# A change to a kernel

A Trainium2 kernel in Tile. Each change is traced through the code before it is run; then its result is given, and at the end why.

## The inputs

From the reference program:

~~~python
D_MODEL = 1024
BATCH = 1
SEQ = 256
DEPTH = 1
GRID_W = 64
N_Q_HEADS = 16
N_KV_HEADS = 4
HEAD_DIM = 64
ROPE_THETA = 10000.0
Q_BLOCK = 128
SSD_EXPAND = 2
D_INNER = SSD_EXPAND * D_MODEL
SSD_HEAD_DIM = 64
N_SSD_HEADS = D_INNER // SSD_HEAD_DIM
N_SSD_GROUPS = 4
D_STATE = 128
D_CONV = 5
CHUNK = 128
D_FF = 4 * D_MODEL
EPS = 1e-6
ATTN_Q_DIM = N_Q_HEADS * HEAD_DIM
ATTN_KV_DIM = N_KV_HEADS * HEAD_DIM
CONV_DIM = D_INNER + 2 * N_SSD_GROUPS * D_STATE
D_IN_PROJ = ATTN_Q_DIM + 2 * ATTN_KV_DIM + CONV_DIM + D_INNER + 2 * N_SSD_HEADS + 2 * D_MODEL
CHUNK_2 = 64
QBLK = 128
MIX_WIDTH = D_MODEL
DIFF_QK_DIM = 64
DIFF_V_DIM = 2 * DIFF_QK_DIM
DIFF_HEADS = (MIX_WIDTH // 2) // DIFF_V_DIM
SB_DIM = 64
SB_HEADS = (MIX_WIDTH // 2) // SB_DIM
NUM_BUCKETS = 32
MAX_DISTANCE = 128
D_FF_2 = ((8 * D_MODEL + 3 * 256 - 1) // (3 * 256)) * 256
DIFF_Q_COLS = DIFF_HEADS * 2 * DIFF_QK_DIM
DIFF_V_COLS = DIFF_HEADS * DIFF_V_DIM
SB_COLS = SB_HEADS * SB_DIM
def setup_inputs(seed=0):
    out = dict(first_inputs(seed))
    for name, value in second_inputs(seed + 1).items():
        if name != "x":
            out[name + "_2"] = value
    return out
def setup_inputs(seed=0):
    import zlib
    import numpy as np
    out = dict(_drawn_inputs(seed))
    spreads = {}
    factors = {'norm1_w': 8.0,
     'norm2_w': 5.201,
     'q_norm_w': 8.0,
     'k_norm_w': 8.0,
     'conv_b': 22.338,
     'ssd_D': 200.0,
     'ssd_norm_w': 25.11,
     'q_norm_w_2': 3.34,
     'k_norm_w_2': 3.428,
     'lambda_q1_2': 8.0,
     'lambda_k1_2': 6.873,
     'lambda_q2_2': 200.0,
     'diff_out_norm_w_2': 24.036,
     'lambda_k2_2': 64.0,
     'sb_out_norm_w_2': 26.501,
     'norm2_w_2': 8.0}
    for name, (base, spread) in spreads.items():
        noise = np.random.default_rng([zlib.crc32(name.encode()), seed]).standard_normal(out[name].shape)
        drawn = base * np.exp(spread * noise) if base else spread * noise
        out[name] = __import__('jax').numpy.asarray(drawn.astype(out[name].dtype))
    for name, factor in factors.items():
        out[name] = (out[name] * factor).astype(out[name].dtype)
    return out
~~~

## The kernel

This version passes the check below. Parts that the changes do not touch are left out, as marked.

~~~python
import math
from contextlib import ExitStack
import concourse.bass as bass
import concourse.tile as tile
from concourse import mybir
from concourse._compat import with_exitstack
F32 = mybir.dt.float32
FR = mybir.dt.float32r
AF = mybir.ActivationFunctionType
ALU = mybir.AluOpType
AX = mybir.AxisListType
PSUM = bass.MemoryType.PSUM
DRAM = bass.MemoryType.DRAM
P = 128
T = 256
D = 1024
KD = D // P
EPS = 1e-6
NEG = -(2.0 ** 100)
SUB = 1024
FFT = 32
FF2T = 22
GRID_C = 12288.0
LAMBDA_INIT = 0.8 - 0.6 * math.exp(-0.3 * 0)
MANUAL = None
AHEAD, FAR = 2, 5
ADA_ATT, ADA_SSD = range(2, 8), range(0, 16, 2)
STARTM = {mybir.EngineType.PE, mybir.EngineType.Activation}
WARM = (6, 8)
MODI = (0, 1, 2, 7)
VEC = {}
_n = 0
for _name, _w in (("n1", 8), ("n2", 8), ("bada", 48), ("convw", 120), ("convb", 24), ("dtb", 1), ("alog", 1),
                  ("dskip", 16), ("ssdn", 16), ("n1b", 8), ("n2b", 8), ("qn2", 1), ("kn2", 1), ("don", 1), ("son", 1)):
    VEC[_name] = (_n, _n + _w)
    _n += _w
NVEC = _n
ROW = {}
_n = 0
for _name, _w in (("wq", 64), ("wqs", 64), ("wk", 64), ("wks", 64), ("lam", 256)):
    ROW[_name] = (_n, _n + _w)
    _n += _w
NROW = _n
CON = {}
NCON = {}
for _g, _l in (("A", (("cos", 128), ("sin", 128))),
               ("B", (("mF", 128), ("mB", 128), ("cLT", 768), ("cR", 8))),
               ("D", (("ntri", 128), ("mS", 128), ("oneh", 512)))):
    _n = 0
    for _name, _w in _l:
        CON[_name] = (_g, _n, _n + _w)
        _n += _w
    NCON[_g] = _n
def stream_widths():
    w = [256, 768, 960] + [1024, 960] * (KD - 1)
    cols = {
        "xs": 9 * KD * P, "z": 16 * KD * P, "vkq": 3 * KD * 512, "ga": 8 * KD * P, "ao": 8 * KD * P,
        "gs": 8 * KD * P, "so": 8 * 16 * P, "wo": 8 * KD * P, "m1": FFT * KD * P, "m2": 8 * FFT * P,
        "in2": 24 * KD * P, "out2": 8 * KD * P, "gu": 2 * FF2T * KD * P, "dn": 8 * FF2T * P,
    }
    for c in cols.values():
        while c > 0:
            w.append(min(SUB, c))
            c -= w[-1]
    return w
WIDTHS = stream_widths()
NSTREAM = P * sum(WIDTHS)
class Stream:
    def __init__(self, nc, flat, pools, ahead=AHEAD, far=0):
        self.nc, self.flat = nc, flat
        self.stage_p, self.h_p, self.l_p = pools
        self.subs = []
        off = 0
        for w in WIDTHS:
            self.subs.append((off, w))
            off += P * w
        self.stage, self.ready = {}, {}
        self.nload = self.nsplit = 0
        self.cur, self.pos = -1, 0
        self.ahead, self.far = ahead, far
    def load(self, upto):
        while self.nload < min(len(self.subs), upto):
            i = self.nload
            off, n = self.subs[i]
            t = self.stage_p.tile([P, SUB], F32, tag="wst", name=f"wst{i}")
            self.nc.sync.dma_start(t[:, 0:n], self.flat[off:off + P * n].rearrange("(p c) -> p c", p=P))
            self.stage[i] = t
            self.nload += 1
    def split(self, upto):
        nc = self.nc
        while self.nsplit < min(len(self.subs), upto):
            i = self.nsplit
            self.load(i + 1)
            n = self.subs[i][1]
            t = self.stage.pop(i)
            wh = self.h_p.tile([P, SUB], FR, tag="wh", name=f"wh{i}")
            wl = self.l_p.tile([P, SUB], FR, tag="wl", name=f"wl{i}")
            nc.scalar.activation(wh[:, 0:n], t[:, 0:n], AF.Copy)
            nc.vector.tensor_tensor(wl[:, 0:n], t[:, 0:n], wh[:, 0:n].bitcast(F32), ALU.subtract)
            self.ready[i] = (wh, wl)
            self.nsplit += 1
    def next(self, cols):
        if self.cur < 0 or self.pos >= self.subs[self.cur][1]:
            self.ready.pop(self.cur, None)
            self.cur += 1
            self.pos = 0
            self.split(self.cur + 1 + self.ahead)
            self.load(self.cur + 1 + self.far)
        wh, wl = self.ready[self.cur]
        a = self.pos
        self.pos += cols
        assert self.pos <= self.subs[self.cur][1]
        return wh[:, a:a + cols], wl[:, a:a + cols]
class Gemm:
    def __init__(self, env, acts, m, evac, per=2, width=T):
        self.env, self.acts, self.m, self.evac, self.per, self.width = env, acts, m, evac, per, width
        self.i, self.ps, self.pend = 0, None, None
    def step(self):
        i, K, w = self.i, len(self.acts), self.width
        if i % self.per == 0:
            self.ps = self.env["bank"]()
        a = (i % self.per) * w
        for k in range(K):
            self.env["mm3"](self.ps[:, a:a + w], self.env["st"].next(P), self.acts[k], k == 0, k == K - 1)
        self.i += 1
        self.flush()
        if self.i % self.per == 0 or self.i == self.m:
            self.pend = (self.evac, i // self.per, self.ps)
        return self.i < self.m
    def flush(self):
        if self.pend is not None:
            f, j, ps = self.pend
            self.pend = None
            f(j, ps)
    def run(self, n=None, between=None):
        n = self.m - self.i if n is None else n
        for _ in range(n):
            self.step()
            if between is not None:
                between()
        if self.i == self.m:
            self.flush()
@with_exitstack
def build(ctx: ExitStack, tc: tile.TileContext, A, out, tap=None, upto=99):
    nc = tc.nc
    V, S, G, PE = nc.vector, nc.scalar, nc.gpsimd, nc.tensor
    if MANUAL:
        ctx.enter_context(tc.manual_schedule(engines=MANUAL))
    def taps(name, ap):
        if tap is not None and name in tap:
            nc.sync.dma_start(tap[name], ap)
    cp = ctx.enter_context(tc.tile_pool(name="cp", bufs=1))
    dr = ctx.enter_context(tc.tile_pool(name="dr", bufs=1, space=DRAM))
    stp = ctx.enter_context(tc.tile_pool(name="stp", bufs=5))
    whp = ctx.enter_context(tc.tile_pool(name="whp", bufs=4))
    wlp = ctx.enter_context(tc.tile_pool(name="wlp", bufs=4))
    fmp = ctx.enter_context(tc.tile_pool(name="fmp", bufs=44))
    wkp = ctx.enter_context(tc.tile_pool(name="wkp", bufs=8))
    wep = ctx.enter_context(tc.tile_pool(name="wep", bufs=2))
    smp = ctx.enter_context(tc.tile_pool(name="smp", bufs=12))
    psg = ctx.enter_context(tc.tile_pool(name="psg", bufs=2, space=PSUM))
    psm = ctx.enter_context(tc.tile_pool(name="psm", bufs=6, space=PSUM))
    uid = [0]
    def nm(p):
        uid[0] += 1
        return f"{p}{uid[0]}"
    def fm(dt=FR):
        return fmp.tile([P, 2, T], dt, tag="fm", name=nm("fm"))
    def wk():
        return wkp.tile([P, 512], F32, tag="wk", name=nm("wk"))
    def we():
        return wep.tile([P, 512], F32, tag="we", name=nm("we"))
    def sm(n=16):
        return smp.tile([P, 32], F32, tag="sm", name=nm("sm"))[:, 0:n]
    def gbank():
        return psg.tile([P, 512], F32, tag="g", name=nm("g"))
    def mbank():
        return psm.tile([P, 512], F32, tag="m", name=nm("m"))
    anyb = [0]
    def abank():
        anyb[0] += 1
        return gbank() if anyb[0] % 4 == 0 else mbank()
    def fl(t):
        return t.rearrange("p a t -> p (a t)")
    def b3(ap2, n, m):
        return ap2.unsqueeze(2).to_broadcast([P, n, m])
    def bc(ap, n):
        return ap.unsqueeze(1).to_broadcast([ap.shape[0], n, ap.shape[1]])
    st = Stream(nc, A["ws"], (stp, whp, wlp))
    def mm3(ps, x, y, first, last, **kw):
        (xh, xl), (yh, yl) = x, y
        PE.matmul(ps, xh, yh, start=first, stop=False, **kw)
        PE.matmul(ps, xh, yl, start=False, stop=False, **kw)
        PE.matmul(ps, xl, yh, start=False, stop=last, **kw)
    env_g = {"bank": gbank, "mm3": mm3, "st": st}
    env_a = {"bank": abank, "mm3": mm3, "st": st}
    def pairs(h, l, n):
        return [(h[k // 2][:, k % 2, :], l[k // 2][:, k % 2, :]) for k in range(n)]
    def split2(h_, l_, src):
        S.activation(h_, src, AF.Copy)
        V.tensor_tensor(l_, src, h_.bitcast(F32), ALU.subtract)
    def pin(ins):
        tc.keep_in_program_order(ins)
    def acts_set(name):
        pin(S.preload_act_table_set(name))
    crow = stp.tile([P, SUB], F32, tag="wst", name="crow")[0:1, :]
    nc.sync.dma_start(crow, A["c"])
    st0_c = ExitStack()
    st0 = st0_c.enter_context(tc.tile_pool(name="st0", bufs=7))
    xt_ = []
    for t in range(2):
        xt_.append(st0.tile([P, D], F32, tag="ada", name=f"xt{t}"))
        nc.sync.dma_start(xt_[t], A["x"][t])
    vec = cp.tile([P, NVEC], F32, name="vec")
    def vc(name, i=0, n=1):
        a = VEC[name][0]
        return vec[:, a + i:a + i + n]
    ones = cp.tile([P, P], F32, name="ones")
    V.memset(ones, 1.0)
    half = cp.tile([P, 32], F32, name="half")
    V.memset(half, -0.5)
    rt0 = cp.tile([P, 4], F32, name="rt0")
    ident = cp.tile([P, P], F32, name="ident")
    G.affine_select(ident, ones, pattern=[[1, P]], compare_op=ALU.is_equal, fill=0.0, base=0, channel_multiplier=-1)
    acts_set("silu_and_others")
    row = cp.tile([P, NROW], F32, name="row")
    con = {"A": cp.tile([P, NCON["A"]], F32, name="conA")}
    def rw(name):
        a, b = ROW[name]
        return row[:, a:b]
    def cn(name):
        g, a, b = CON[name]
        return con[g][:, a:b]
    modv = cp.tile([P, 48], F32, name="modv")
    cs = cp.tile([P, D], F32, name="cs")
    adat = {}
    def ada_load(m, pool=stp):
        adat[m] = pool.tile([P, D], F32, tag="wst" if pool is stp else "ada", name=f"ada{m}")
        nc.sync.dma_start(adat[m], A["ada"][m])
    def ada_go(m):
        t = adat.pop(m)
        V.scalar_tensor_tensor(t, t, 1.0, cs, ALU.mult, ALU.mult, accum_out=modv[:, m:m + 1])
    class Rstd:
        def __init__(self, n):
            self.n, self.acc, self.first = n, cp.tile([P, 512], F32, tag="acc", name=nm("acc")), True
        def add(self, x):
            if self.first:
                S.activation(self.acc, x, AF.Square)
            else:
                sq = we()
                S.activation(sq, x, AF.Square)
                G.tensor_tensor(self.acc, self.acc, sq, ALU.add)
            self.first = False
        def tokens(self, parts=None):
            pss = [mbank(), mbank()]
            parts = [self.acc] if parts is None else parts
            r = cp.tile([P, 2], F32, tag="rtok", bufs=2, name=nm("rtok"))
            for j, acc in enumerate(parts):
                for t in range(2):
                    for i in range(2):
                        PE.matmul(pss[t][:, 0:1], acc[:, i * T + t * P:i * T + (t + 1) * P], ones[:, 0:1],
                                  start=j == 0 and i == 0, stop=j == len(parts) - 1 and i == 1)
            for t in range(2):
                V.tensor_scalar(r[:, t:t + 1], pss[t][:, 0:1], 1.0 / self.n, EPS, ALU.mult, ALU.add)
            G.tensor_tensor(r, r, half[:, 0:2], ALU.pow)
            return r
        def finish(self, parts=None, r=None):
            r = self.tokens(parts) if r is None else r
            d = wk()[:, 0:T]
            ps = mbank()[:, 0:T]
            for t in range(2):
                V.tensor_scalar(d[:, t * P:(t + 1) * P], ident, r[:, t:t + 1], None, ALU.mult)
                PE.matmul(ps[:, t * P:(t + 1) * P], ones, d[:, t * P:(t + 1) * P], start=True, stop=True)
            o = cp.tile([P, T], F32, tag="rstd", bufs=2, name=nm("rstd"))
            S.activation(o, ps, AF.Copy)
            return o
    ada_load(0, st0)
    st.load(1)
    ada_load(1, st0)
    nc.sync.dma_start(vec, A["vec"])
    st.load(3)
    ada_load(2, st0)
    ada_load(3, st0)
    st.load(5)
    with tc.manual_schedule(engines=STARTM) if STARTM else ExitStack():
        warm = gbank()
        def warmup(n):
            for _ in range(n):
                PE.matmul(warm[:, 0:P], ones, ones, start=True, stop=True)
        warmup(WARM[0])
        psc = [mbank(), mbank()]
        for i in range(2):
            PE.matmul(psc[i], ones[0:1, :], crow[:, i * 512:(i + 1) * 512], start=True, stop=True)
        warmup(WARM[1])
        junk = [wk() for _ in range(4)]
        rt = cp.tile([P, 2], F32, name="rt")
        for i in range(2):
            S.activation(junk[i], xt_[0][:, i * 512:(i + 1) * 512], AF.Square, accum_out=rt0[:, i:i + 1])
        S.activation(cs[:, 0:512], psc[0], AF.Silu)
        S.activation(junk[2], xt_[1][:, 0:512], AF.Square, accum_out=rt0[:, 2:3])
        V.scalar_tensor_tensor(junk[3], xt_[1][:, 512:D], 1.0, xt_[1][:, 512:D], ALU.mult, ALU.mult, accum_out=rt0[:, 3:4])
        S.activation(cs[:, 512:D], psc[1], AF.Silu)
        V.tensor_tensor(rt, rt0[:, 0::2], rt0[:, 1::2], ALU.add)
        V.tensor_scalar(rt, rt, 1.0 / D, EPS, ALU.mult, ALU.add)
        G.tensor_tensor(rt, rt, half[:, 0:2], ALU.pow)
        ada_go(0)
        dg = wk()[:, 0:T]
        for t in range(2):
            V.tensor_scalar(dg[:, t * P:(t + 1) * P], ident, rt[:, t:t + 1], None, ALU.mult)
        st.split(1)
        ada_go(1)
        xr = [fm(F32) for _ in range(4)]
        pst = [mbank() for _ in range(4)]
        def turn(k):
            for i in range(2):
                for t in range(2):
                    c = 2 * k + i
                    PE.matmul(pst[k][:, i * T + t * P:i * T + (t + 1) * P], xt_[t][:, c * P:(c + 1) * P], dg[:, t * P:(t + 1) * P],
                              start=True, stop=True)
            S.activation(fl(xr[k]), pst[k], AF.Copy)
        shc = cp.tile([P, 8], F32, name="shc")
        g1c = cp.tile([P, 8], F32, name="g1c")
        b1s = cp.tile([P, 8], F32, name="b1s")
        G.tensor_scalar(b1s, vc("bada", 8, 8), 1.0, None, ALU.add)
        hh = [fm() for _ in range(4)]
        hl = [fm() for _ in range(4)]
        hk = pairs(hh, hl, 8)
        def modulate(k):
            sh, g_ = shc[:, k:k + 1], g1c[:, k:k + 1]
            G.tensor_scalar(sh, modv[:, 2 * k:2 * k + 1], vc("bada", k), None, ALU.add)
            G.tensor_scalar(g_, modv[:, 2 * k + 1:2 * k + 2], b1s[:, k:k + 1], vc("n1", k), ALU.add, ALU.mult)
            t = we()[:, 0:T]
            x_ = xr[k // 2][:, k % 2, :]
            S.activation(hk[k][0], x_, AF.Identity, bias=sh, scale=g_)
            S.activation(t, x_, AF.Identity, bias=sh, scale=g_)
            return lambda: V.tensor_tensor(hk[k][1], t, hk[k][0].bitcast(F32), ALU.subtract)
        turn(0)
        lo = modulate(0)
        st.split(2)
        lo()
        st.split(3)
        banks = [gbank() for _ in range(2)] + [mbank() for _ in range(6)]
        for k in range(KD):
            if k + 2 < KD:
                ada_load(2 * k + 4, st0)
                ada_load(2 * k + 5, st0)
                st.load(2 * k + 7)
            else:
                st.far = FAR
            for i in range(16):
                n = P if i < 15 else 64
                o = banks[i // 2][0:n, (i % 2) * T:(i % 2 + 1) * T]
                mm3(o, st.next(n), hk[k], k == 0 and i % 2 == 0, k == KD - 1, skip_group_check=True)
                if k == 0 and i in (1, 3, 5):
                    turn((i + 1) // 2)
                if k + 1 < KD and i == MODI[0]:
                    ada_go(2 * k + 2)
                if k + 1 < KD and i == MODI[1]:
                    ada_go(2 * k + 3)
                if k + 1 < KD and i == MODI[2]:
                    lo = modulate(k + 1)
                if k + 1 < KD and i == MODI[3]:
                    lo()
            if k == 3:
                nc.sync.dma_start(con["A"], A["conA"])
                nc.sync.dma_start(row, A["row"])
    st0_c.close()
    phB = ExitStack()
    bp = phB.enter_context(tc.tile_pool(name="phB", bufs=1))
    bp2 = phB.enter_context(tc.tile_pool(name="phB2", bufs=2))
    con["B"] = bp.tile([P, NCON["B"]], F32, name="conB")
    nc.sync.dma_start(con["B"], A["conB"])
    adan = [16, 16]
    def ada_step():
        if adan[0] < 48:
            ada_load(adan[0])
            adan[0] += 1
        if adan[1] < adan[0] - 1 or adan[0] == 48 and adan[1] < 48:
            ada_go(adan[1])
            adan[1] += 1
    def ada_upto(n):
        while adan[1] < n:
            ada_step()
    BC = [fm(F32) for _ in range(4)]
    XS = [fm(F32) for _ in range(8)]
    Z = [fm(F32) for _ in range(8)]
    def dest(m):
        return BC[m // 2][:, m % 2, :] if m < 8 else XS[(m - 8) // 2][:, (m - 8) % 2, :]
    def conv(m):
        ch = m + 16 if m < 8 else m - 8
        raw = dest(m)
        w = lambda i: vc("convw", 5 * ch + i)
        acc = wk()[:, 0:T]
        S.activation(acc, raw, AF.Copy, scale=w(2))
        for i in (0, 1, 3, 4):
            s = i - 2
            a, b = max(0, -s), T - max(0, s)
            V.scalar_tensor_tensor(acc[:, a:b], raw[:, a + s:b + s], w(i), acc[:, a:b], ALU.mult, ALU.add)
        return lambda: S.activation(raw, acc, AF.Silu, bias=vc("convb", ch))
    def evac_raw(ps, m, n):
        t = BC[m // 2] if m < 8 else XS[(m - 8) // 2]
        if n == 2:
            S.activation(fl(t), ps, AF.Copy)
        else:
            S.activation(t[:, m % 2, :], ps[:, 0:T], AF.Copy)
    todo, last = list(range(15)) + list(range(16, 24)) + [15], [None]
    def conv_step():
        f = last[0]
        last[0] = conv(todo.pop(0)) if todo else None
        if f:
            f()
    for b in range(8):
        evac_raw(banks[b], 2 * b, 2 if b < 7 else 1)
    dtv = cp.tile([64, T], F32, name="dtv")
    S.activation(dtv, banks[7][0:64, T:2 * T], AF.Identity, bias=vec[0:64, VEC["dtb"][0]:VEC["dtb"][1]])
    Gemm(env_g, hk, 9, lambda j, ps: evac_raw(ps, 16 + 2 * j if j < 4 else 15, 2 if j < 4 else 1)).run(between=conv_step)
    Gemm(env_g, hk, 16, lambda j, ps: S.activation(fl(Z[j]), ps, AF.Silu)).run(between=conv_step)
    while last[0]:
        conv_step()
# ... lines 420 to 426 left out
    H, F_, B_ = slice(0, 64), slice(0, 32), slice(32, 64)
    dA = [dr.tile([2, 32, 2, 384], FR, name=f"dA{q}") for q in range(2)]
    dL = [dr.tile([2, 2, 32, T], FR, name=f"dL{q}") for q in range(2)]
    def half2():
        t = fm(F32)
        return t[H, 0, :], t[H, 1, :]
    def decays():
# ... lines 434 to 465 left out
        for q in range(2):
            cum = fl(fm(F32))[H, 0:258].rearrange("p (c t) -> p c t", c=2)
            V.memset(cum[:, :, 0:1], 0.0)
            for c in range(2):
                V.tensor_tensor_scan(cum[:, c, 1:129], ones[H, :], a2[q][:, c * P:(c + 1) * P], 0.0, ALU.mult, ALU.add)
            l3 = lr[q].rearrange("p (c t) -> p c t", c=2)
            V.tensor_scalar(l3[F_], cum[F_, :, 1:129], 1.0, None, ALU.mult)
# ... lines 473 to 481 left out
            yield
            hi, lo, l2 = fl(fm())[H, 0:384], fl(fm())[H, 0:384], fm()
            split2(hi, lo, al_)
            for k, t in ((0, hi), (1, lo)):
                nc.gpsimd.dma_start(dA[q].rearrange("d h k c -> k (d h) c")[k], t)
            split2(l2[H, 0, :], l2[H, 1, :], lr[q])
# ... lines 488 to 494 left out
    mFr = bp.tile([P, 2, P], FR, name="mFr")
    idr = bp.tile([P, P], FR, name="idr")
    S.activation(idr, ident, AF.Copy)
    S.activation(mFr[:, 0, :], cn("mF"), AF.Copy)
    S.activation(mFr[:, 1, :], cn("mB"), AF.Copy)
    Rt = [bp.tile([P, 4, T], FR, name=f"R{i}") for i in range(2)]
    for i in range(2):
        V.tensor_copy(Rt[i], cn("cR")[:, 4 * i:4 * i + 4].unsqueeze(2).to_broadcast([P, 4, T]))
    LT = {}
    def load_R(g, half):
        for q in range(2):
            r0 = 32 if q == 0 else 96
            nc.gpsimd.dma_start(Rt[half][r0:r0 + 4], dL[q][:, :, 8 * g + 4 * half:8 * g + 4 * half + 4, :].rearrange("d k h c -> (d k) h c"))
    def load_LT(g):
        lt = bp2.tile([P, 2, 384], FR, tag="LT", name=f"LT{g}")
        S.activation(lt.rearrange("p d c -> p (d c)"), cn("cLT"), AF.Copy)
        for q in range(2):
            r0 = 64 * q
            nc.gpsimd.dma_start(lt[r0:r0 + 16], dA[q][:, 8 * g:8 * g + 8].rearrange("d h k c -> (h k) d c"))
        LT[g] = lt
    tabs = {}
    for q, sc in (("q", 0.125), ("k", 1.0)):
        c_, s_ = cp.tile([P, 2, 64], F32, name=f"c{q}"), cp.tile([P, 2, 64], F32, name=f"s{q}")
        V.scalar_tensor_tensor(c_, cn("cos").rearrange("p (t d) -> p t d", t=2), sc, bc(rw("w" + q), 2), ALU.mult, ALU.mult)
        V.scalar_tensor_tensor(s_, cn("sin").rearrange("p (t d) -> p t d", t=2), sc, bc(rw("w" + q + "s"), 2), ALU.mult, ALU.mult)
        tabs[q] = (c_, s_)
    def gemm_tm(pss, k0=0, k1=KD):
        for k in range(k0, k1):
            w = st.next(512)
            for t in range(2):
                mm3(pss[t], (hk[k][0][:, t * P:(t + 1) * P], hk[k][1][:, t * P:(t + 1) * P]), w, k == 0, k == KD - 1)
    def head_rstd(pss, nh, d, post=None, r=None):
        ss = sm(2 * nh)
# ... lines 528 to 556 left out
    rq = [cp.tile([P, 16], F32, name=f"rq{i}") for i in range(2)]
# ... lines 558 to 571 left out
    def q_stats(pss, half):
        head_rstd(pss, 8, 64, r=rq[half])
    def q_trans(pss, half):
        o = [rope(pss[t], 8, t, "q") for t in range(2)]
        def go():
            for i in range(2):
                qps = gbank()
                for t in range(2):
                    for a in range(2):
                        c = 2 * i + a
                        PE.transpose(qps[:, a * T + t * P:a * T + (t + 1) * P], o[t][:, c * P:(c + 1) * P], ident)
                S.activation(fl(qT[2 * half + i]), qps, AF.Copy)
        return go
# ... lines 585 to 590 left out
    for t in range(2):
        for g in range(2):
            PE.transpose(kps[:, g * T + t * P:g * T + (t + 1) * P], ko[t][:, g * P:(g + 1) * P], ident)
    S.activation(fl(kT), kps, AF.Copy)
    q_stats(ps0, 0)
# ... lines 596 to 598 left out
    GA = [fm(F32) for _ in range(4)]
# ... lines 600 to 607 left out
    def at_scores(pi):
        gp = pi // 4
        pss = [mbank(), mbank()]
        for t in range(2):
            for par in range(2):
                o = 64 * par
                PE.matmul(pss[par][:, t * T:(t + 1) * T], qT[pi // 2][o:o + 64, pi % 2, t * P:(t + 1) * P], kT[o:o + 64, gp, :],
                          start=True, stop=True)
        res = []
        for par in range(2):
# ... lines 618 to 620 left out
            nmx = sm(2)
            V.tensor_reduce(nmx, ps.rearrange("p (a k) -> p a k", a=2), AX.X, ALU.max, negate=True)
            V.tensor_tensor(nmx, nmx, r2, ALU.mult)
            p_ = wk()
# ... lines 625 to 630 left out
    def at_diag(res):
        d_ = wk()
        for par in range(2):
            rs = sm(2)
            V.reciprocal(rs, res[par][1])
            for t in range(2):
                V.tensor_scalar(d_[:, (2 * par + t) * P:(2 * par + t + 1) * P], ident, rs[:, t:t + 1], None, ALU.mult)
        return d_
    def at_turn(res, d_):
        PT = []
        for par in range(2):
            pp = mbank()
            for t in range(2):
                for kt in range(2):
                    PE.matmul(pp[:, kt * T + t * P:kt * T + (t + 1) * P], res[par][0][:, t * T + kt * P:t * T + (kt + 1) * P],
                              d_[:, (2 * par + t) * P:(2 * par + t + 1) * P], start=True, stop=True)
            w = wk()
            if par == 0:
# ... lines 649 to 653 left out
    def at_values(pi, PT):
        po = mbank()[:, 0:T]
        for kt in range(2):
            for par in range(2):
                g = 2 * (pi // 4) + par
                PE.matmul(po[64 * par:64 * par + 64, :], Vt[:, kt, g * 64:(g + 1) * 64], PT[par][:, kt * T:(kt + 1) * T],
                          start=kt == 0, stop=kt == 1, skip_group_check=True)
        split2(ah[pi // 2][:, pi % 2, :], al[pi // 2][:, pi % 2, :], po)
    sc = {0: at_scores(0)}
# ... lines 663 to 683 left out
    CB = []
    for g in range(4):
        ps = mbank()
        for s_ in range(2):
            PE.matmul(ps[:, s_ * T:(s_ + 1) * T], BC[g // 2][:, g % 2, s_ * P:(s_ + 1) * P], BC[2 + g // 2][:, g % 2, :],
                      start=True, stop=True)
        t = fm(F32)
        S.activation(fl(t), ps, AF.Copy)
# ... lines 692 to 698 left out
    GS = [fm(F32) for _ in range(4)]
# ... lines 700 to 703 left out
    def ssd_decay(j):
# ... lines 705 to 707 left out
        def ex(o, d, a, lc, mask):
            PE.matmul(o, lt[:, d, a:a + P], R[:, hs, lc * P:(lc + 1) * P], start=True, stop=not mask)
            if mask:
                PE.matmul(o, idr, mFr[:, d, :].unsqueeze(1).to_broadcast([P, 2, P]), start=False, stop=True)
        pa, pb, pc = mbank(), mbank(), mbank()
        pa3 = pa.rearrange("p (h l) -> p h l", h=2)
        pb3 = pb.rearrange("p (h l) -> p h l", h=2)
        pc4 = pc.rearrange("p (h x l) -> p h x l", h=2, x=2)
        ex(pa3[:, :, 0:P], 0, 0, 0, True)
        ex(pa3[:, :, P:T], 0, T, 1, False)
        ex(pc4[:, :, 0, :], 1, 0, 0, True)
        ex(pc4[:, :, 1, :], 0, P, 1, True)
        ex(pb3[:, :, P:T], 1, P, 1, True)
        ex(pb3[:, :, 0:P], 1, T, 0, False)
        M = bp2.tile([P, 2, 2, T], F32, tag="M", name=f"M{j}")
# ... lines 723 to 728 left out
        for s_ in range(2):
            PE.transpose(pt[:, s_ * P:(s_ + 1) * P], xs[:, s_ * P:(s_ + 1) * P], ident)
        xt = wk()[:, 0:T]
        S.activation(xt, pt, AF.Copy)
# ... lines 733 to 736 left out
    def ssd_out(j, M, xt):
        py = mbank()[:, 0:T]
        for s_ in range(2):
            for q in range(2):
                PE.matmul(py[64 * q:64 * q + 64, :], xt[:, s_ * P + 64 * q:s_ * P + 64 * q + 64], M[:, q, s_, :],
                          start=s_ == 0, stop=s_ == 1, skip_group_check=True)
        def post():
            xs = XS[j // 2][:, j % 2, :]
            if j % 2 == 0:
                ypair.append(wk())
            y = ypair[-1][:, (j % 2) * T:(j % 2 + 1) * T]
            V.scalar_tensor_tensor(y, xs, vc("dskip", j), py, ALU.mult, ALU.add)
            V.tensor_tensor(y, y, Z[j // 2][:, j % 2, :], ALU.mult)
            h_, l_ = yh[j // 2][:, j % 2, :], yl[j // 2][:, j % 2, :]
            S.activation(h_, y, AF.Copy, scale=vc("ssdn", j))
            V.scalar_tensor_tensor(l_, y, vc("ssdn", j), h_.bitcast(F32), ALU.mult, ALU.subtract)
            if j % 2 == 1:
                rs_ssd.add(ypair[-1])
        return post
    cur, post = ssd_decay(0), None
    for j in range(16):
        if j % 4 == 1 and j < 12:
            load_LT(j // 4 + 1)
        if j % 2 == 1 and j // 2 + 2 < 8:
            n = j // 2 + 2
            load_R(n // 2, n % 2)
# ... lines 763 to 775 left out
    def ev_so(j, ps):
        t = we()
        V.tensor_tensor(t, ps, fl(GS[j]), ALU.mult)
        V.tensor_tensor(t, t, fl(GA[j]), ALU.add)
        split2(fl(mh[j]), fl(ml[j]), t)
# ... lines 781 to 790 left out
    md = cp.tile([P, 4, 8], F32, name="md")
    phC = ExitStack()
    cp3 = phC.enter_context(tc.tile_pool(name="phC", bufs=1))
    xgh = cp3.tile([P, 8, T + 2], FR, name="xgh")
    xgl = cp3.tile([P, 8, T + 2], FR, name="xgl")
# ... lines 796 to 805 left out
    for k in range(4):
        nc.sync.dma_start(x1[k], A["xT"][:, 2 * k:2 * k + 2, :])
    xk = [x1[k // 2][:, k % 2, :] for k in range(8)]
    def ev_wo(j, ps):
        for i in range(2):
            m = 2 * j + i
            V.scalar_tensor_tensor(xk[m], ps[:, i * T:(i + 1) * T], gate1[:, m:m + 1], xk[m], ALU.mult, ALU.add)
            S.activation(xgh[:, m, 0:T], xk[m], AF.Copy, scale=g2[:, m:m + 1])
            V.scalar_tensor_tensor(xgl[:, m, 0:T], xk[m], g2[:, m:m + 1], xgh[:, m, 0:T].bitcast(F32), ALU.mult, ALU.subtract)
        rs2.add(fl(x1[j]))
# ... lines 816 to 821 left out
    def ev_m1(m, ps):
        w = we()
        t, v = w[:, 0:T], w[:, T:2 * T]
        b = sm(1)
        V.tensor_copy(b, ps[:, T:T + 1])
        V.tensor_tensor(t, ps[:, 0:T], r2[0], ALU.mult)
        S.activation(t, t, AF.Relu, bias=b)
        S.activation(v, t, AF.Square)
        split2(fh[m // 2][:, m % 2, :], fl_[m // 2][:, m % 2, :], v)
# ... lines 831 to 840 left out
    def ev_m2(j, ps):
        for i in range(2):
            m = 2 * j + i
            V.scalar_tensor_tensor(xk[m], ps[:, i * T:(i + 1) * T], md[:, 3, m:m + 1], xk[m], ALU.mult, ALU.add)
            h_, l_ = uh[j][:, i, :], ul[j][:, i, :]
            S.activation(h_, xk[m], AF.Copy, scale=vc("n1b", m))
            V.scalar_tensor_tensor(l_, xk[m], vc("n1b", m), h_.bitcast(F32), ALU.mult, ALU.subtract)
        rsu.add(fl(x1[j]))
# ... lines 849 to 855 left out
    dp = phD.enter_context(tc.tile_pool(name="phD", bufs=1))
    dp2 = phD.enter_context(tc.tile_pool(name="phD2", bufs=2))
    con["D"] = dp.tile([P, NCON["D"]], F32, name="conD")
    nc.sync.dma_start(con["D"], A["conD"])
    relb = dp.tile([32, 4], F32, name="relb")
    nc.sync.dma_start(relb, A["relb"])
    psq = [mbank(), mbank()]
    gemm_tm(psq, 0, 2)
# ... lines 864 to 866 left out
    bias = dp.tile([P, 4, 384], F32, name="bias")
    dB = dr.tile([4, P, 512], F32, name="dB")
    ps = gbank()
    PE.matmul(ps[0:4, :], relb, cn("oneh")[0:32, :], start=True, stop=True)
    w = wk()[0:4, :]
    S.activation(w, ps[0:4, :], AF.Copy)
    nc.sync.dma_start(dB, w.unsqueeze(1).to_broadcast([4, P, 512]))
    for h in range(4):
        skew = dB[h].rearrange("p c -> (p c)")[P - 1:P - 1 + P * 511].rearrange("(p c) -> p c", c=511)[:, 0:T]
        nc.sync.dma_start(bias[:, h, P:384], skew)
        nc.sync.dma_start(bias[:, h, 0:P], skew[:, P:T])
    V.memset(bias[0:64, :, 64:128], NEG)
    V.memset(bias[0:64, :, 320:384], NEG)
    gemm_tm(psq, 5, 8)
    rT2 = cp.tile([P, 2], F32, name="rT2")
# ... lines 882 to 889 left out
    lam = cp.tile([P, 1], F32, name="lam")
    V.scalar_tensor_tensor(lam, lt_[:, 0:1], LAMBDA_INIT, lt_[:, 1:2], ALU.add, ALU.subtract)
    donw = cp.tile([P, 1], F32, name="donw")
# ... lines 893 to 899 left out
    def dnorm(pss, sc):
        r = head_rstd(pss, 8, 64, rT2)
        us = []
        for t in range(2):
            V.tensor_scalar(r[:, 8 * t:8 * t + 8], r[:, 8 * t:8 * t + 8], rT[:, t:t + 1], sc, ALU.mult, ALU.mult)
            u = wk()
            V.tensor_tensor(u.rearrange("p (h d) -> p h d", d=64), pss[t].rearrange("p (h d) -> p h d", d=64),
                            b3(r[:, 8 * t:8 * t + 8], 8, 64), ALU.mult)
            us.append(u)
        return us
    def dtrans(us, dst, wn):
        for i in range(2):
            tp = mbank()
            for t in range(2):
                for a in range(2):
                    h = 2 * i + a
                    PE.transpose(tp[:, a * T + t * P:a * T + (t + 1) * P], us[t][:, h * P:(h + 1) * P], ident)
            S.activation(fl(dst[i]), tp, AF.Copy, scale=vc(wn))
    uq = dnorm(psq, 0.125)
# ... lines 919 to 928 left out
    AT = {}
    def d_scores(h):
        w = dp2.tile([P, 2, 384], F32, tag="dl", name=f"dl{h}")
        pss = [mbank()[:, 0:384] for _ in range(2)]
        for a, b, n0 in ((0, P, P), (P, 384, T)):
            for c in range(2):
                o = 64 * c
                q_, k_ = dqT[h // 2][o:o + 64, h % 2, :], dkT[h // 2][o:o + 64, h % 2, :]
                q0 = 0 if a == 0 else P
                PE.matmul(pss[c][:, a:b], q_[:, q0:q0 + P], k_[:, 0:n0], start=True, stop=True)
        for c in range(2):
            V.tensor_tensor(w[:, c, :], pss[c], bias[:, h, :], ALU.add)
        sss = []
        for a, b in ((0, P), (P, 384)):
            nmx = sm(2)
            V.tensor_reduce(nmx, w[:, :, a:b], AX.X, ALU.max, negate=True)
            ss = sm(2)
            for c in range(2):
# ... lines 947 to 949 left out
    def d_mix(w, sss):
        for (a, b), ss in zip(((0, P), (P, 384)), sss):
            V.reciprocal(ss, ss)
            V.tensor_scalar(ss[:, 1:2], ss[:, 1:2], lam, None, ALU.mult)
            V.tensor_scalar(w[:, 1, a:b], w[:, 1, a:b], ss[:, 1:2], None, ALU.mult)
            V.scalar_tensor_tensor(w[:, 0, a:b], w[:, 0, a:b], ss[:, 0:1], w[:, 1, a:b], ALU.mult, ALU.subtract)
    def d_turn(h, w):
        pt = mbank()[:, 0:384]
        for k0 in range(0, 384, P):
            PE.transpose(pt[:, k0:k0 + P], w[:, 0, k0:k0 + P], ident)
        at = dp2.tile([P, 384], F32, tag="at", name=f"at{h}", bufs=4)
        S.activation(at, pt, AF.Copy)
        AT[h] = at
# ... lines 963 to 971 left out
    nones = dp.tile([P, P], F32, name="nones")
    V.memset(nones, -1.0)
    mSr = dp.tile([P, P], FR, name="mSr")
    S.activation(mSr, mS, AF.Copy)
    idr2 = dp.tile([P, P], FR, name="idr2")
    S.activation(idr2, ident, AF.Copy)
    dv = [fl(fm(F32)) for _ in range(2)]
    sv = [fl(fm(F32)) for _ in range(2)]
    def s_log(h):
        o = 64 * (h % 2)
        q_, k_ = sqT[h // 4][o:o + 64, (h // 2) % 2, :], skT[h // 4][o:o + 64, (h // 2) % 2, :]
        z = mbank()[:, 0:384]
        PE.matmul(z[:, 0:T], k_[:, 0:P], q_, start=True, stop=True)
        PE.matmul(z[:, T:384], k_[:, P:T], q_[:, P:T], start=False, stop=True, skip_group_check=True)
        e = wk()[:, 0:384]
        S.activation(e, z, AF.Abs)
        S.activation(e, e, AF.Exp, scale=-1.0)
        S.activation(e, e, AF.Ln, bias=1.0)
# ... lines 990 to 994 left out
    def s_exp(h, z, e):
        kw = dict(start=False, skip_group_check=True)
        PE.matmul(z[:, 0:P], idr2, mSr, stop=False, **kw)
        PE.matmul(z[:, T:384], idr2, mSr, stop=False, **kw)
        PE.matmul(z[:, 0:T], ntri, e[:, 0:T], stop=False, **kw)
        PE.matmul(z[:, P:T], nones, e[:, T:384], stop=True, **kw)
        PE.matmul(z[:, T:384], ntri, e[:, T:384], stop=True, **kw)
        a = fl(fm(F32))[:, 0:384]
        S.activation(a, z, AF.Exp)
        return a
# ... lines 1005 to 1014 left out
        S.activation(dv[t], psd[t], AF.Copy, scale=rT[:, t:t + 1])
# ... lines 1016 to 1021 left out
        S.activation(sv[t], psd[t], AF.Copy, scale=rT[:, t:t + 1])
    xh = [fm() for _ in range(4)]
    xl = [fm() for _ in range(4)]
    def out_norm(pss, nh, d):
        r = head_rstd(pss, nh, d)
        us = []
        for t in range(2):
            u = wk()
            V.tensor_tensor(u.rearrange("p (h d) -> p h d", d=d), pss[t].rearrange("p (h d) -> p h d", d=d),
                            b3(r[:, t * nh:(t + 1) * nh], nh, d), ALU.mult)
            us.append(u)
        return us
    def mix_out(us, k0, wcol):
        for i in range(2):
            tp = mbank()
            for a in range(2):
                for t in range(2):
                    c = 2 * i + a
                    PE.transpose(tp[:, a * T + t * P:a * T + (t + 1) * P], us[t][:, c * P:(c + 1) * P], ident)
            k = (k0 + 2 * i) // 2
            S.activation(fl(xh[k]), tp, AF.Copy, scale=wcol)
            V.scalar_tensor_tensor(fl(xl[k]), tp, wcol, fl(xh[k]).bitcast(F32), ALU.mult, ALU.subtract)
# ... lines 1044 to 1055 left out
    for t in range(2):
        po = mbank()
        for h in range(8):
            o = po[:, h * 64:(h + 1) * 64]
            if t == 0:
                PE.matmul(o, SA[h][:, 0:P], sv[0][:, h * 64:(h + 1) * 64], start=True, stop=True)
            else:
                PE.matmul(o, SA[h][:, P:T], sv[0][:, h * 64:(h + 1) * 64], start=True, stop=False)
                PE.matmul(o, SA[h][:, T:384], sv[1][:, h * 64:(h + 1) * 64], start=False, stop=True)
        pos.append(po)
    mix_out(ud, 0, donw)
# ... lines 1067 to 1069 left out
    def out2(half, m):
        for k in range(4 * half, 4 * half + 4):
            mm3(banks[m // 2][:, (m % 2) * T:(m % 2 + 1) * T], st.next(P), xx[k], k == 0 and m % 2 == 0, k == 7, skip_group_check=True)
    for m in range(8):
        out2(0, m)
# ... lines 1075 to 1097 left out
    def ev_gu(j, ps):
        w = we()
        V.tensor_tensor(w.rearrange("p (a t) -> p a t", a=2), ps.rearrange("p (a t) -> p a t", a=2), bc(rg[0], 2), ALU.mult)
        S.activation(w[:, 0:T], w[:, 0:T], AF.Silu)
        V.tensor_tensor(w[:, 0:T], w[:, 0:T], w[:, T:2 * T], ALU.mult)
        split2(wh_[j // 2][:, j % 2, :], wl_[j // 2][:, j % 2, :], w[:, 0:T])
# ... lines 1104 to 1107 left out
    def ev_dn(j, ps):
        V.tensor_tensor(fl(x1[j]), ps, fl(x1[j]), ALU.add)
        nc.sync.dma_start(out[:, 2 * j:2 * j + 2, :], x1[j])
    Gemm(env_a, pairs(wh_, wl_, FF2T), 8, ev_dn).run()
def _fm_cols(np, w):
    K, M = w.shape
    return w.reshape(K // P, P, M // P, P).transpose(1, 2, 0, 3).reshape(P, -1)
def _tm_cols(np, w):
    K, M = w.shape
    return w.reshape(K // P, P, M // 512, 512).transpose(1, 2, 0, 3).reshape(P, -1)
def host_inputs(np, I):
    f = lambda n: np.asarray(I[n])
    w_in = f("w_in")[0]
    q, k, v, xs, B, C, z, dt, ga, gs = np.split(w_in, [1024, 1280, 1536, 3584, 4096, 4608, 6656, 6720, 7744], axis=1)
    heads = [(2 * gp + par) * 4 + i for gp in range(2) for i in range(4) for par in range(2)]
    qp = q.reshape(D, 16, 64)[:, heads].reshape(D, D)
    ao = f("w_attn_out")[0].reshape(16, 64, D)[heads].reshape(D, D)
    first = np.concatenate([B, C, xs[:, :896], dt], axis=1).reshape(KD, P, 1984).transpose(1, 0, 2).reshape(P, -1)
    w2 = f("w_in_2")[0]
    dq, dk, dv, sq, sk, sv = np.split(w2, 6, axis=1)
    o2 = f("w_out_2")[0].reshape(2, 4, P, 8, P).transpose(2, 0, 3, 1, 4).reshape(P, -1)
    gu = np.concatenate([f("w_gate_2")[0].reshape(KD, P, FF2T, 1, P), f("w_up_2")[0].reshape(KD, P, FF2T, 1, P)],
                        axis=3).transpose(1, 2, 3, 0, 4).reshape(P, -1)
    fmc, tmc = (lambda w: _fm_cols(np, w)), (lambda w: _tm_cols(np, w))
    parts = [first, fmc(xs[:, 1024:]), fmc(xs[:, 896:1024]), fmc(z), tmc(np.concatenate([v, k], axis=1)), tmc(qp), fmc(ga), fmc(ao), fmc(gs),
# ... lines 1133 to 1137 left out
    for w in WIDTHS:
        ws[o:o + P * w] = allc[:, a:a + w].ravel()
        o += P * w
        a += w
    assert a == allc.shape[1]
    wt = f("w_ada")[0].T.reshape(6, 8, P, D)
    order = [(s, m) for m in range(8) for s in (0, 1)] + [(s, m) for s in (2, 3, 4, 5) for m in range(8)]
    ada = np.stack([wt[s, m] for s, m in order])
    col = lambda a: np.asarray(a).reshape(-1, P).T
    vec = np.empty((P, NVEC), np.float32)
    def put(name, a):
        s, e = VEC[name]
        vec[:, s:e] = a
    put("n1", col(f("norm1_w")[0]))
    put("n2", col(f("norm2_w")[0]))
    put("bada", col(f("b_ada")[0]))
    put("convw", f("conv_w")[0].reshape(5, 24, P).transpose(2, 1, 0).reshape(P, 120))
    put("convb", col(f("conv_b")[0]))
    rep = lambda a: np.concatenate([a, a])[:, None]
    put("dtb", rep(f("dt_bias")[0].reshape(64)))
    put("alog", rep(f("A_log")[0].reshape(64)))
    put("dskip", col(np.repeat(f("ssd_D")[0], 64)))
    put("ssdn", col(f("ssd_norm_w")[0]))
    put("n1b", col(f("norm1_w_2")[0]))
    put("n2b", col(f("norm2_w_2")[0]))
    put("qn2", rep(f("q_norm_w_2")[0]))
    put("kn2", rep(f("k_norm_w_2")[0]))
    put("don", f("diff_out_norm_w_2")[0][:, None])
    put("son", rep(f("sb_out_norm_w_2")[0]))
    sw = np.arange(64).reshape(2, 2, 16)[:, ::-1].ravel()
    qn, kn = f("q_norm_w")[0], f("k_norm_w")[0]
    row1 = np.concatenate([qn, qn[sw], kn, kn[sw], f("lambda_q1_2")[0], f("lambda_k1_2")[0], f("lambda_q2_2")[0], f("lambda_k2_2")[0]])
    row = np.ascontiguousarray(np.broadcast_to(row1, (P, NROW)))
    return {
        "x": np.ascontiguousarray(f("x")[0].reshape(2, P, D)), "xT": np.ascontiguousarray(f("x")[0].T.reshape(KD, P, T).transpose(1, 0, 2)), "c": np.ascontiguousarray(f("c")[0]),
        "ws": ws, "ada": np.ascontiguousarray(ada), "vec": vec, "row": row, **host_consts(np), "relb": np.ascontiguousarray(f("rel_bias_2")),
    }
def host_consts(np):
    con = {g: np.zeros((P, n), np.float32) for g, n in NCON.items()}
    def put(name, a):
        g, s, e = CON[name]
        con[g][:a.shape[0], s:e] = a
    inv = (np.float32(10000.0) ** (-np.arange(0, 32, 2, dtype=np.float32) / np.float32(32))).astype(np.float32)
    pos = np.arange(T)
    ang = np.stack([(pos // 64).astype(np.float32)[:, None] * inv, (pos % 64).astype(np.float32)[:, None] * inv], axis=1)
    cos, sin = np.cos(ang, dtype=np.float32), np.sin(ang, dtype=np.float32)
    c = np.stack([cos, cos], axis=2).reshape(2, P, 64).transpose(1, 0, 2).reshape(P, 128)
    s = np.stack([-sin, sin], axis=2).reshape(2, P, 64).transpose(1, 0, 2).reshape(P, 128)
    put("cos", c)
    put("sin", s)
    r, cidx = np.arange(P)[:, None], np.arange(P)[None, :]
    put("mF", np.where(cidx >= r, 0.0, NEG))
    put("mB", np.where(cidx <= r, 0.0, NEG))
    put("ntri", np.where(r >= cidx, -1.0, 0.0))
    put("mS", np.where(r < cidx, 0.0, NEG))
    lt = np.zeros((P, 2, 384))
    cr = np.zeros((P, 8))
    for base in (32, 96):
        lt[base:base + 2, 0] = 1
        lt[base + 2:base + 4, 1] = 1
    for base in (0, 64):
        for h in range(8):
            cr[base + 2 * h:base + 2 * h + 2, h] = 1
    put("cLT", lt.reshape(P, 768))
    put("cR", cr)
    rel = np.arange(512) - 255
    n = np.abs(rel)
    nf = np.maximum(n, 1).astype(np.float32)
    large = 8 + (np.log(nf / np.float32(8)) / np.float32(math.log(128 / 8)) * np.float32(8)).astype(np.int32)
    bucket = (rel > 0) * 16 + np.where(n < 8, n, np.minimum(large, 15))
    put("oneh", (np.arange(32)[:, None] == bucket[None, :]).astype(np.float32))
    return {"con" + g: a for g, a in con.items()}
_INS = ["x", "xT", "c", "ws", "ada", "vec", "row", "conA", "conB", "conD", "relb"]
_OUTS = [((P, KD, T), "float32")]
def kernel(**inputs):
# ... lines 1213 to 1217 left out
    arrays, A = {}, {}
    for name in _INS:
        a = host[name]
        arrays[f"in_{name}_dram"] = a
        A[name] = nc.dram_tensor(f"in_{name}_dram", a.shape, mybir.dt.from_np(a.dtype), kind="ExternalInput").ap()
    out = nc.dram_tensor("out_0_dram", _OUTS[0][0], F32, kind="ExternalOutput").ap()
# ... lines 1224 to 1226 left out
    o = np.asarray(r.results[0]["out_0_dram"])
    return np.ascontiguousarray(o.transpose(1, 0, 2).reshape(D, T).T).reshape(1, T, D)
~~~

## The check

Each version is built for the chip and then run in the instruction-level simulator with its race detector on. The run must end, and the outputs must be finite and agree with the reference within bounds. A version can fail by a data race, a semaphore race, a deadlock, NaN or inf, wrong values, a read of memory that it has not written, or a refusal by the build. The simulator fills memory that was never written with NaN and refuses most reads of bytes that still belong to an earlier tile. Tile gives a tile its slot at its first write; tiles of one tag take their slots in the order in which the code first writes them, while other ready work may be reordered; a deadlock over slots is found when the kernel is built.

## Change 1, to the kernel above

~~~diff
--- before.py
+++ after.py
@@ -25,7 +25,7 @@
 MANUAL = None
 AHEAD, FAR = 2, 5
 ADA_ATT, ADA_SSD = range(2, 8), range(0, 16, 2)
-STARTM = {mybir.EngineType.PE, mybir.EngineType.Activation}
+STARTM = {mybir.EngineType.PE, mybir.EngineType.DVE, mybir.EngineType.Activation}
 WARM = (6, 8)
 MODI = (0, 1, 2, 7)
 VEC = {}
@@ -66,7 +66,7 @@
 WIDTHS = stream_widths()
 NSTREAM = P * sum(WIDTHS)
 class Stream:
-    def __init__(self, nc, flat, pools, ahead=AHEAD, far=0):
+    def __init__(self, nc, flat, pools, ahead=-1, far=0):
         self.nc, self.flat = nc, flat
         self.stage_p, self.h_p, self.l_p = pools
         self.subs = []
@@ -203,14 +203,15 @@
         tc.keep_in_program_order(ins)
     def acts_set(name):
         pin(S.preload_act_table_set(name))
-    crow = stp.tile([P, SUB], F32, tag="wst", name="crow")[0:1, :]
-    nc.sync.dma_start(crow, A["c"])
+    cc = cp.tile([P, KD], F32, name="cc")
+    nc.sync.dma_start(cc, A["c"])
     st0_c = ExitStack()
     st0 = st0_c.enter_context(tc.tile_pool(name="st0", bufs=7))
     xt_ = []
     for t in range(2):
         xt_.append(st0.tile([P, D], F32, tag="ada", name=f"xt{t}"))
         nc.sync.dma_start(xt_[t], A["x"][t])
+    cd = st0.tile([P, D], F32, tag="ada", name="cd")
     vec = cp.tile([P, NVEC], F32, name="vec")
     def vc(name, i=0, n=1):
         a = VEC[name][0]
@@ -288,18 +289,21 @@
             for _ in range(n):
                 PE.matmul(warm[:, 0:P], ones, ones, start=True, stop=True)
         warmup(WARM[0])
+        S.activation(cc, cc, AF.Silu)
         psc = [mbank(), mbank()]
+        for k in range(KD):
+            V.tensor_scalar(cd[:, k * P:(k + 1) * P], ident, cc[:, k:k + 1], None, ALU.mult)
         for i in range(2):
-            PE.matmul(psc[i], ones[0:1, :], crow[:, i * 512:(i + 1) * 512], start=True, stop=True)
+            PE.matmul(psc[i], ones, cd[:, i * 512:(i + 1) * 512], start=True, stop=True)
         warmup(WARM[1])
         junk = [wk() for _ in range(4)]
         rt = cp.tile([P, 2], F32, name="rt")
         for i in range(2):
             S.activation(junk[i], xt_[0][:, i * 512:(i + 1) * 512], AF.Square, accum_out=rt0[:, i:i + 1])
-        S.activation(cs[:, 0:512], psc[0], AF.Silu)
+        S.activation(cs[:, 0:512], psc[0], AF.Copy)
         S.activation(junk[2], xt_[1][:, 0:512], AF.Square, accum_out=rt0[:, 2:3])
         V.scalar_tensor_tensor(junk[3], xt_[1][:, 512:D], 1.0, xt_[1][:, 512:D], ALU.mult, ALU.mult, accum_out=rt0[:, 3:4])
-        S.activation(cs[:, 512:D], psc[1], AF.Silu)
+        S.activation(cs[:, 512:D], psc[1], AF.Copy)
         V.tensor_tensor(rt, rt0[:, 0::2], rt0[:, 1::2], ALU.add)
         V.tensor_scalar(rt, rt, 1.0 / D, EPS, ALU.mult, ALU.add)
         G.tensor_tensor(rt, rt, half[:, 0:2], ALU.pow)
@@ -335,12 +339,15 @@
             S.activation(t, x_, AF.Identity, bias=sh, scale=g_)
             return lambda: V.tensor_tensor(hk[k][1], t, hk[k][0].bitcast(F32), ALU.subtract)
         turn(0)
-        lo = modulate(0)
-        st.split(2)
-        lo()
-        st.split(3)
         banks = [gbank() for _ in range(2)] + [mbank() for _ in range(6)]
         for k in range(KD):
+            if k > 0:
+                ada_go(2 * k)
+                ada_go(2 * k + 1)
+            lo = modulate(k)
+            st.split(2 * k + 2)
+            lo()
+            st.split(2 * k + 3)
             if k + 2 < KD:
                 ada_load(2 * k + 4, st0)
                 ada_load(2 * k + 5, st0)
@@ -348,22 +355,15 @@
             else:
                 st.far = FAR
             for i in range(16):
+                if k == 0 and i in (2, 4, 6):
+                    turn(i // 2)
+                if k == KD - 1 and i == 8:
+                    st.ahead = AHEAD
                 n = P if i < 15 else 64
                 o = banks[i // 2][0:n, (i % 2) * T:(i % 2 + 1) * T]
                 mm3(o, st.next(n), hk[k], k == 0 and i % 2 == 0, k == KD - 1, skip_group_check=True)
-                if k == 0 and i in (1, 3, 5):
-                    turn((i + 1) // 2)
-                if k + 1 < KD and i == MODI[0]:
-                    ada_go(2 * k + 2)
-                if k + 1 < KD and i == MODI[1]:
-                    ada_go(2 * k + 3)
-                if k + 1 < KD and i == MODI[2]:
-                    lo = modulate(k + 1)
-                if k + 1 < KD and i == MODI[3]:
-                    lo()
-            if k == 3:
-                nc.sync.dma_start(con["A"], A["conA"])
-                nc.sync.dma_start(row, A["row"])
+    nc.sync.dma_start(con["A"], A["conA"])
+    nc.sync.dma_start(row, A["row"])
     st0_c.close()
     phB = ExitStack()
     bp = phB.enter_context(tc.tile_pool(name="phB", bufs=1))
@@ -1169,7 +1169,7 @@
     row1 = np.concatenate([qn, qn[sw], kn, kn[sw], f("lambda_q1_2")[0], f("lambda_k1_2")[0], f("lambda_q2_2")[0], f("lambda_k2_2")[0]])
     row = np.ascontiguousarray(np.broadcast_to(row1, (P, NROW)))
     return {
-        "x": np.ascontiguousarray(f("x")[0].reshape(2, P, D)), "xT": np.ascontiguousarray(f("x")[0].T.reshape(KD, P, T).transpose(1, 0, 2)), "c": np.ascontiguousarray(f("c")[0]),
+        "x": np.ascontiguousarray(f("x")[0].reshape(2, P, D)), "xT": np.ascontiguousarray(f("x")[0].T.reshape(KD, P, T).transpose(1, 0, 2)), "c": np.ascontiguousarray(f("c")[0].reshape(KD, P).T),
         "ws": ws, "ada": np.ascontiguousarray(ada), "vec": vec, "row": row, **host_consts(np), "relb": np.ascontiguousarray(f("rel_bias_2")),
     }
 def host_consts(np):
~~~

### Trace

1. The diff, hunk by hunk.
- `STARTM` gains the DVE, so PE, Activation and DVE all follow program order inside the start block.
- `Stream` defaults to `ahead=-1`, which affects `split` in `next` and tags wh, wl.
- `crow` (tag wst, 1 partition) is replaced by `cc`, [128,8] in pool cp.
- `cd`, [128,1024], joins tag ada of `st0` (7 slots).
- Silu runs on `cc`. Eight diagonal products fill `cd`, the two `psc` matmuls contract 128 partitions, and `cs` is a Copy.
- The `modulate`, `split` and `ada_go` calls move to the head of each k trip. `turn` moves to before i = 2, 4, 6, and `st.ahead = AHEAD` is set at k=7, i=8.
- The `conA` and `row` DMAs move behind the loop.
- The host array `c` becomes `reshape(KD, P).T`.

2. Values of `cs`. The host gives cc[p,k] = c[128k+p], shape (128, 8), and `ascontiguousarray` wraps the transposed result, so the DMA matches `cc`. The tensor_scalar makes cd[p,128k+j] = ident[p,j]·silu(cc[p,k]). The matmul `ones`.T @ `cd` gives, for every output row, the sum over p, which is silu(c[128k+j]). That is the old broadcast row. All eight 128-column blocks of `cd` are written before the two 512-column matmuls read them, so no NaN enters. Each output is 512 fp32, one bank. Both operands are F32 in SBUF. Each sum has one nonzero term, so no rounding grows beyond the fp32 matmul itself.

3. Who writes the operands? `cc` comes from the first sync DMA. `S.activation(cc, cc, AF.Silu)` works in place after it, behind `acts_set("silu_and_others")`. `ident` comes from the GpSimd `affine_select` printed above. Elementwise in-place use on the same addresses carries no overlap shift. Tile tracks DMA to ACT to DVE to PE. `cs` with Copy reads finished `psc` banks; `junk` and `rt0` are unchanged.

4. Tag ada, 7 slots, by first write: xt0, xt1, ada0, ada1, ada2, ada3, cd. That is exactly 7; although `cd` is declared third, its slot comes at the DVE write. Could ada4 starve? Before the loop `ada_go(0)` and `ada_go(1)` are traced, and `cd` is last read by `psc[1]`. At k=0, xt0, xt1, ada2 and ada3 remain live, so three slots are free for ada4 and ada5. The x tiles end at `turn(3)`. At k=1, ada2 and ada3 are consumed, then ada6 and ada7 load. At k=5, 14 and 15 load; at k=7 `ada_go(14)`, `ada_go(15)` consume them. That count closes, and `adan=[16,16]` still matches.

5. Tag wst, 5 slots. Without `crow`, wst0 to wst4 load at once. At k=0 the splits take 0, 1, 2; `st.load(7)` adds 5, 6, leaving 3 to 6 staged. k=1 splits 3, 4 and loads 7, 8. k=5 ends with load(17), so subs up to 16. At k=6, subs 13, 14 split; with far=5, cur=13 loads to 18, cur=14 loads to 19: staged 15 to 19, five. k=7 splits 15, 16; cur=15 loads 20. Then cur=16 splits 17, 18 and loads 21. The count never passes 5.

6. Does `ready` always hold the sub that `next` reads? Widths are 256, 768, 960 for k=0, then 1024, 960. Trip k needs subs through 2k+2, and `st.split(2 * k + 3)` covers those indices exactly. With ahead=-1, `self.split(self.cur + 1 + self.ahead)` is split(cur), which adds nothing: cur=0 gives split(0), and sub 0 is already split. At k=7, sub 15 serves i=0 to 7 (8·128 columns); at i=8 ahead is already 2 when cur becomes 16, so split(19) runs. The next Gemm at cur=17 calls split(20), the old behaviour. Had ahead stayed -1, sub 17 would be missing; the assignment at i=8 comes in time.

7. Tags wh and wl, 4 slots. k=0 uses subs 0, 1, 2. At k=1, sub 3 takes the fourth and sub 4 takes sub 0's, whose matmuls are all traced earlier. At k=7, subs 15, 16 take the slots of 11, 12, and 17, 18 those of 13, 14. No slot waits on a matmul that comes later in program order.

8. PSUM. The old `turn` ran after i = 1, 3, 5; the new one runs before 2, 4, 6, the same place in the PE stream. First writes on tag m: psc0, psc1, pst0, pst1, pst2, banks[2], pst3, banks[3], onward. pst3 is the seventh and takes psc0's slot, freed by the `cs` Copy issued earlier; banks[3] takes psc1's; banks[4] to [7] take pst0 to pst3, all evacuated by Copies traced before. Tag g: `warm`, banks[0], then banks[1] in warm's slot. `start` remains on even i of k=0. The Trainium skill's PSUM page says a start clears bits over the bank in the quadrants written, and without it a matmul overwrites where the bit is clear; the i odd halves rely on that as before, and i=14 covers 128 partitions ahead of the 64-row i=15.

9. Can the added DVE order form a cycle with ACT and PE? For each k the order is `ada_go` (DVE), `modulate` (GpSimd, ACT), split 2k+1 (ACT, DVE), `lo` (DVE), split 2k+2, matmuls. Every dependency and each slot release points backwards in program order. Tag we (2 slots) has one `t` per trip, released by `lo()`. wk holds 4 junk and `dg` of 8. No cycle appears.

10. `modulate(k)` reads modv columns 2k, 2k+1, written by `ada_go` just above for k>0 and before the loop for k=0. It also reads `xr[k // 2]`: k=2 uses xr[1], turned at k=0, i=2. `hk[k]` high and low are both written before that trip's matmuls.

11. `conA` and `row` are first read in `tabs`, much later; the DMAs are still traced before it. `phB` tiles are separate.

12. Space. Main pools: 90112 + 20480 + 32768 + 16384 + 4096 + 1536 = 165376. Printed cp tiles are about 17136, st0 is 28672; total about 211,200 against about 212,800, with left-out cp tiles unknown. `cc` adds 32 bytes; `cd` adds none, as the pool keeps 7 slots. Only an almost exactly full layout would be refused.

13. The riskiest access is the seventh ada tile `cd` together with ada4; it closes with `ada_go(0)` and the `psc` matmuls before the loop. The riskiest state change is `ahead=-1`, closed by `st.split(2 * k + 3)` and the reset at i=8. No fault was found; the forecast is a pass, with the small leftover in the unseen space total.

Verdict before the run: it passes the check (chance of passing: 90 in 100).

### Result

The version passed the check.

## Why change 1 passed

A near version deadlocked:

~~~text
DeadlockException: Deadlock detected!
Tile cd_138 (needed by I-141, InstTensorScalarPtr from kernel.py::295) is waiting for a slot of tag 'wst' of pool 'stp' (bufs=5); all of that tag's slots are held by wst0_111, wst1_116, wst2_118, wst3_124, wst4_126.
Tile ada5_231 (needed by I-232, InstDMACopy from kernel.py::239) is waiting for a slot of tag 'ada' of pool 'st0' (bufs=7); all of that tag's slots are held by ada0_109, ada1_113, ada2_120, ada3_122, ada4_229, xt0_92, xt1_94.
If the tiles on a line above must be live at the same time, raise bufs= for their tag or give some of them another tag.
  line 1224, in kernel: with tile.TileContext(nc) as tc:
~~~

From that version to this one:

~~~diff
--- before.py
+++ after.py
@@ -212,4 +212,5 @@
         xt_.append(st0.tile([P, D], F32, tag="ada", name=f"xt{t}"))
         nc.sync.dma_start(xt_[t], A["x"][t])
+    cd = st0.tile([P, D], F32, tag="ada", name="cd")
     vec = cp.tile([P, NVEC], F32, name="vec")
     def vc(name, i=0, n=1):
@@ -290,5 +291,4 @@
         warmup(WARM[0])
         S.activation(cc, cc, AF.Silu)
-        cd = stp.tile([P, SUB], F32, tag="wst", name="cd")
         psc = [mbank(), mbank()]
         for k in range(KD):
~~~

The easiest place to break is the slot of `cd`. Its first write, `V.tensor_scalar(cd[:, k * P:(k + 1) * P], ident, ...)`, stands before `ada_go(0)` and `st.split(1)`, so no slot that those calls release can serve it.

Tiles of one tag are first written in code order (a rule given with the check). In tag `ada` that order is xt0, xt1, ada0 to ada3, then `cd`: seven tiles for `bufs=7`. `cd = st0.tile([P, D], F32, tag="ada", name="cd")` therefore gets a free slot, and ada4 follows once earlier tiles are released.

The near version used `stp.tile([P, SUB], F32, tag="wst", name="cd")`. Its message lists all five `wst` slots as held by wst0 to wst4, which `st.load(1)`, `st.load(3)` and `st.load(5)` had filled. wst0 is released only by `st.split(1)`. Its ScalarE copy is queued behind `S.activation(cs[:, 0:512], psc[0], AF.Copy)`, which needs the `psc` matmul, which needs `cd`. Its VectorE subtract is behind the `cd` write too, since `STARTM` holds both engines in program order. That is the cycle.

The second line of the message follows: ada5 finds seven `ada` slots held, because `ada_go(0)` also stands behind `cd`.

The build finds this deadlock, so no program reaches a chip.

The trace in hindsight. The forecast was right. Step 4 decided it: six `ada` tiles come before `cd`, which makes exactly seven, and its slot is given at the VectorE write. Step 5 saw wst0 to wst4 fill all five `wst` slots but did not say what a `cd` there would meet; step 9 supplied the engine order that makes such a wait permanent. Recounted: staged subs 15 to 19 at k=6 are five; `split(19)` at cur=16 covers subs 17 and 18; the space sum, with each cp slot padded to 32 bytes, is 165376 + 17344 + 28672 = 211392 bytes. Step 12 rested on left-out cp tiles; the pass settles that the layout fits.

To carry over. When a new tile joins a slot tag inside a block that keeps engines in program order, count the tiles of that tag first written before it, and check that any slot it needs is released by instructions ahead of its first write on those engines.
